# A change to a kernel

A Trainium2 kernel in raw Bass. Each change is traced through the code before it is run; then its result is given, and at the end why.

## The inputs

From the reference program:

~~~python
D_MODEL = 1024
BATCH = 1
SEQ = 512
DEPTH = 2
CHUNK = 64
Q_BLOCK = 128
EPS = 1e-6
MLA_HEADS = 6
MLA_Q_RANK = 256
MLA_KV_RANK = 128
MLA_NOPE = 64
MLA_ROPE = 32
MLA_V = 64
ROPE_THETA = 10000.0
DIFF_HEADS = 6
DIFF_QK = 32
DIFF_V = 2 * DIFF_QK
CH_HEADS = 4
CH_HD = 64
CH_LEFT = 8
CH_BAND = (CH_LEFT + 1) * CHUNK
REL_MAX = 256
N_REL = REL_MAX + CHUNK
MLA_WIDTH = MLA_HEADS * MLA_V
DIFF_WIDTH = DIFF_HEADS * DIFF_V
CH_WIDTH = CH_HEADS * CH_HD
MIX_WIDTH = MLA_WIDTH + DIFF_WIDTH + CH_WIDTH
IN_MLA = MLA_Q_RANK + MLA_KV_RANK + MLA_ROPE
IN_DIFF = 2 * DIFF_HEADS * 2 * DIFF_QK + DIFF_HEADS * DIFF_V
IN_CH = 3 * CH_WIDTH
IN_WIDTH = IN_MLA + IN_DIFF + IN_CH
D_FF = 2816
CONV_W = 3
DEPTH_2 = 1
N_HEADS_ATTN = 8
HEAD_DIM = 64
D_ATTN = N_HEADS_ATTN * HEAD_DIM
D_SSM = D_MODEL // 2
SSM_GROUP = 16
N_SSM_GROUPS = D_SSM // SSM_GROUP
SSM_STATE = 64
DT_MIN = 1e-3
DT_MAX = 1e-1
N_EXPERT_GROUPS = 4
EXPERTS_PER_GROUP = 8
TOP_K = 2
D_EXPERT = D_MODEL // 4
def setup_inputs(seed=0):
    out = dict(first_inputs(seed))
    for name, value in second_inputs(seed + 1).items():
        if name != "x":
            out[name + "_2"] = value
    return out
def setup_inputs(seed=0):
    import zlib
    import numpy as np
    out = dict(_drawn_inputs(seed))
    spreads = {}
    factors = {'mla_q_norm': 3.001,
     'mla_kv_norm': 2.957,
     'diff_norm': 3.172,
     'mla_out_norm': 2.887,
     'chunk_out_norm': 4.49,
     'norm_mix_g_2': 2.827,
     'q_norm_g_2': 7.855,
     'k_norm_g_2': 5.667,
     'ssm_A_re_2': 64.0,
     'ssm_B_im_2': 2.765,
     'ssm_C_re_2': 2.673,
     'b_router_group_2': 29.057,
     'b_router_expert_2': 8.0,
     'ssm_C_im_2': 2.835,
     'norm_ffn_g_2': 3.905}
    for name, (base, spread) in spreads.items():
        noise = np.random.default_rng([zlib.crc32(name.encode()), seed]).standard_normal(out[name].shape)
        drawn = base * np.exp(spread * noise) if base else spread * noise
        out[name] = __import__('jax').numpy.asarray(drawn.astype(out[name].dtype))
    for name, factor in factors.items():
        out[name] = (out[name] * factor).astype(out[name].dtype)
    return out
~~~

## The kernel

This version passes the check below. Parts that the changes do not touch are left out, as marked.

~~~python
import math
from contextlib import ExitStack
import concourse.bass as bass
from concourse import mybir
F32 = mybir.dt.float32
F32R = mybir.dt.float32r
I32 = mybir.dt.int32
ALU = mybir.AluOpType
ACT = mybir.ActivationFunctionType
AX_X = mybir.AxisListType.X
P = 128
T = 512
# ... lines 13 to 78 left out
for _u, (_k, _h, _m, _i) in enumerate(MAPS):
    if _m == 0:
        PBLOCKS.append([_k, _h, _i, [_u]])
    else:
        PBLOCKS[-1][3].append(_u)
# ... lines 84 to 88 left out
PAIR = 2 * NQ
PAIRS = HEADS // 2
assert all({PBLOCKS[t][0] for t in range(p * PAIR, p * PAIR + PAIR)} == {PBLOCKS[p * PAIR][0]} for p in range(PAIRS))
# ... lines 92 to 104 left out
def attention_order():
    order = [BETWEEN[-1]]
    scored = 0
    for t in range(NPB + VALUE_LAG + NQ):
        ahead = t | 1 if t < FIRST_MLA else t
        while scored < NMAPS and (t >= NPB or scored <= max(PBLOCKS[min(ahead, NPB - 1)][3])):
            order.append(("scores", scored))
            scored += 1
        pair, kc = divmod(t - VALUE_LAG - PAIR + 1, PAIR)
        if 0 <= pair < PAIRS and kc < NQ:
            order.append(("heads", pair, kc))
        if LAG <= t < NPB + LAG:
            order.append(("turn", t - LAG))
        if t in BETWEEN:
            order.append(BETWEEN[t])
# ... lines 120 to 167 left out
FH, FD = 8, 64
SSM = D // 2
SG, SC, SN = 32, 16, 64
ST = SG * SN // P
SPC = 2 * SC
YT = SSM // P
# ... lines 174 to 190 left out
for _name, _n in (("mix_norm", KD), ("ffn_norm", KD), ("q_gain", 1), ("k_gain", 1), ("b_forget", 1), ("d_skip", YT),
                  ("a_re", ST), ("a_im", ST), ("log_dt", ST), ("w_f", KD * FH), ("w_router", KD * NR), ("b_router", NR),
# ... lines 193 to 197 left out
MID_TILES = [("u", 2), ("u", 3)] + [("g", n) for n in range(YT * 2)] + [("v", b, c) for b in range(2) for c in range(2)]
MID_TILES += [("g", n) for n in range(YT * 2, YT * 4)]
MID_TILES += [("q", n) for n in range(4)] + [("k", n) for n in range(4)]
FIRST_QK = len(MID_TILES) - 8
MID_BLOCKS = len(MID_TILES) // 2
MID_OF_PAIR = [range(0, 2)] + [range(3 * p - 1, min(3 * p + 2, FIRST_QK)) for p in range(1, ST // 2)]
assert MID_OF_PAIR[-1][-1] == FIRST_QK - 1
B2_GLU = B2_MID + MID_BLOCKS
# ... lines 206 to 213 left out
REST_SPLIT = MID_SPLIT + MID_BLOCKS
RING0 = LAYERS * LAYER_BLOCKS // RING * 16
assert LAYERS * LAYER_BLOCKS % RING == 0
def attention2_order():
    order = []
    for t in range(FH * NQ + VALUE_LAG2 + NQ):
        if t < FH * NQ:
            order.append(("scores2", t))
        pair, kc = divmod(t - VALUE_LAG2 - PAIR + 1, PAIR)
        if 0 <= pair < FH // 2 and kc < NQ:
            order.append(("heads2", pair, kc))
        if LAG2 <= t < FH * NQ + LAG2:
            order.append(("turn2", t - LAG2))
    return order
def second_outputs():
    out = [("norm2", 0), ("norm2", 1)]
    out += [("u", 0), ("u", 1)]
    for pair in range(0, ST, 2):
        out += [("B", pair + s, part) for part in range(2) for s in range(2)]
        for j, i in enumerate(MID_OF_PAIR[pair // 2]):
# ... lines 234 to 244 stand in the diff
    out += [("glu", m) for m in range(1, YT)] + [("pssm", m) for m in range(KD)]
    out += attention2_order()
    out += [("pattn", m) for m in range(KD)] + [("w_out2", m) for m in range(KD)]
    out += [("norm2", 2)]
    out += [("router", c) for c in range(NQ)] + [("ht", n) for n in range(2 * NQ)]
    out += [("count", 0)] + [("rank", c) for c in range(NQ)] + [("lists", 0), ("experts", 0)]
    return out
SECOND_OUT = second_outputs()
PLACE2 = {name: n + 1 for n, name in enumerate(SECOND_OUT)}
SECOND0 = (LAYERS + 1) * PER_LAYER
def done2(*name):
    return SECOND0 + PLACE2[name]
def last_use2(n):
    if n == B2_U:
        return "u", 1
    if n < B2_GLU:
        return MID_TILES[2 * (n - B2_MID) + 1]
    if n < B2_PSSM:
        return "glu", YT - 1
# ... lines 264 to 276 left out
def build(nc, a, out):
    with ExitStack() as ctx:
# ... lines 279 to 308 left out
        extra = sb("extra", [P, (4 + 1 + 1 + EXTRA_PROBS) * T + P * NQ * (NQ + 1) // 2])
# ... lines 310 to 348 left out
        s5 = sb("s5", [P, 20, ST])
# ... lines 350 to 352 left out
        vpow = sb("vpow", [P, 9, 2, ST])
        (wf_split,) = second_names(("wf_split", [P, 2, KD * FH], F32R))
        wf_part = sb("wf_part", [P, 2, KD * FH])
        cmix_high = second_names(*[(f"cmix_high{n}", [P, T], F32R) for n in range(2)])
        cmix = [sb(f"cmix{n}", [P, ST * SPC]) for n in range(2)]
# ... lines 358 to 377 left out
        qa = part(FH * T).rearrange("p (h t) -> p h t", h=FH)
        ka = part(FH * T).rearrange("p (h t) -> p h t", h=FH)
        va = part(NQ * FH * FD).rearrange("p (c v) -> p c v", c=NQ)
        us = part(YT * T).rearrange("p (c t) -> p c t", c=YT)
        ys = part(YT * T).rearrange("p (c t) -> p c t", c=YT)
# ... lines 383 to 387 left out
        fg = [extra[:, 16 * T:17 * T], extra[:, 17 * T:18 * T], cmix[0][:], cmix[1][:], rt_tiles[0]]
# ... lines 389 to 391 left out
        qk_place = extra[:, 0:8 * T].rearrange("p (c t) -> p c t", c=8)
        qk_scale = extra[:, 8 * T:16 * T].rearrange("p (c t) -> p c t", c=8)
        us_high = us_split.rearrange("p (k t) -> p k t", k=YT)
# ... lines 395 to 402 left out
        w_part.append(h_flat[:, 0:SLOT])
        w_high.append(h_low_flat[:, 0:SLOT])
        part2 = [h_flat[:, 0:SLOT], ys.rearrange("p c t -> p (c t)"), h_flat[:, SLOT:2 * SLOT], extra[:, 0:SLOT]]
        high2 = [h_low_flat[:, 0:SLOT], ys_split, h_low_flat[:, SLOT:2 * SLOT], w2_first[0]]
        for n in range(BLOCKS_OUT2):
            lo = (1 - n % 2) * SLOT
            part2.append(h_flat[:, lo:lo + SLOT])
            high2.append(h_low_flat[:, lo:lo + SLOT])
# ... lines 411 to 426 left out
        bmat = extra[:, 16 * T:18 * T].rearrange("p (a c n) -> p a c n", a=YT, c=2)
        cmat = [v.rearrange("p (s c) -> p s c", s=ST) for v in (cmix[0][:], rt[:, 0:4].rearrange("p a c e -> p (a c e)"), cmix[1][:])]
# ... lines 429 to 442 left out
        powers_d = nc.dram_tensor("powers_d", [ST, P, 2 * T], F32, kind="Internal").ap()
# ... lines 444 to 446 left out
        bank = [ctx.enter_context(nc.psum_tensor(f"bank{b}", [P, T], F32)) for b in range(8)]
# ... lines 448 to 450 left out
        def c2(name, n=None):
            lo, hi = CON2[name]
            return con2[:, lo:hi] if n is None else con2[:, lo + n:lo + n + 1]
# ... lines 454 to 456 left out
        pe_done = sem("pe_done")
# ... lines 458 to 525 left out
        f_out = sem("f_out")
        f_step = sem("f_step")
        cum_in = sem("cum_in")
        qk_filled = sem("qk_filled")
        qk_raw = sem("qk_raw")
        qk_sq = sem("qk_sq")
        qk_log = sem("qk_log")
        qk_rst = sem("qk_rst")
        qk_norm = sem("qk_norm")
# ... lines 535 to 538 left out
        rotated = sem("rotated")
# ... lines 540 to 593 left out
        def _(sp):
# ... lines 595 to 643 left out
            def load2(n, src):
                if n >= RING:
                    sp.wait_ge(pe_done, done2(*last_use2(n - RING)))
# ... lines 647 to 653 left out
            sources.update({("g", 2 * n + 1): a["w2_g"][n] for n in range(2 * YT)})
            sources.update({("q", 2 * n + 1): a["w2_in"][2 + n] for n in range(2)})
            sources.update({("k", 2 * n + 1): a["w2_in"][4 + n] for n in range(2)})
            for b in range(MID_BLOCKS):
# ... lines 658 to 669 left out
            def load_expert(e):
# ... lines 671 to 673 left out
                elif slot == EXPERT_SLOTS:
# ... lines 675 to 679 left out
            sp.wait_ge(pe_done, done2("w_out2", KD - 1))
            load_expert(EARLY_EXPERTS + 1)
            sp.wait_ge(pe_done, done2("norm2", 2))
# ... lines 683 to 720 left out
        def _(pe):
            order = []
            def finish(ins, *name):
                order.append(name)
# ... lines 725 to 736 left out
            for l in range(LAYERS):
# ... lines 738 to 790 left out
                def up_tile(name, n):
# ... lines 792 to 799 left out
                    elif name == "uk":
# ... lines 801 to 811 left out
                for name in attention_order():
                    step, n = name[0], name[1]
                    if step == "scores":
# ... lines 815 to 819 left out
                        elif n == 0:
# ... lines 821 to 827 left out
                        elif kind == "diff":
# ... lines 829 to 836 left out
                    elif step == "token":
                        token_tile(*name[1:])
                    elif step in ("uq", "uk", "uv"):
                        up_tile(*name)
                    elif step == "turn":
# ... lines 842 to 854 left out
                    else:
                        kind, kc = PBLOCKS[PAIR * n][0], name[2]
                        o = bank[5]
                        if kc == 0:
                            pe.wait_ge(turned, l * NPB + PAIR * (n + 1))
# ... lines 860 to 907 left out
                def ffn_out(m, lo, hi):
# ... lines 909 to 921 left out
                    elif hi == JF:
# ... lines 923 to 950 left out
            def mid_tile(i):
                name, n = MID_TILES[i][0], B2_MID + i // 2
# ... lines 953 to 958 left out
                elif i < FIRST_QK + 2:
                    pe.wait_ge(g_out, i - 3)
                elif i >= FIRST_QK + 4:
                    pe.wait_ge(qk_raw, i - FIRST_QK - 3)
                if i >= FIRST_QK:
                    dst = bank[(0, 1, 6, 7)[(i - FIRST_QK) % 4]]
# ... lines 965 to 975 left out
                finish(ins, *MID_TILES[i])
            def state_outputs(pair):
                a_ = pair // 4
                pe.wait_ge(rotated, pair + 2)
                if pair % 4 == 0 and a_ >= 2:
                    pe.wait_ge(y_step, YSTEPS * (a_ - 2) + 1)
                for n in range(4):
                    for st in (pair, pair + 1):
                        r = st % 4 * SPC
                        ins = pe.matmul(bank[2 + a_ % 2][r:r + SPC, :], cmat[min(n, 2)][:, st, :], cs[st % 2][:, n, :],
                                        start=n == 0, stop=n == 3)
                        if n == 3:
                            finish(ins, "C", st)
            pe.wait_ge(b_copied, 1)
            pe.wait_ge(cmixed, 1)
            for pair in range(0, ST, 2):
                if pair:
                    pe.wait_ge(z_ready, 2 * pair)
                if pair % 4 == 0:
                    pe.wait_ge(u_out, pair // 4 + 1)
                for cc in range(2):
                    for st in (pair, pair + 1):
                        r = st % 4 * SPC
                        finish(pe.matmul(bank[4 + 2 * (st % 2) + cc][:], bmat[r:r + SPC, st // 4, cc, :], us[r:r + SPC, st // 4, :],
                                         start=True, stop=True), "B", st, cc)
                for j, i in enumerate(MID_OF_PAIR[pair // 2]):
# ... lines 1002 to 1008 stand in the diff
                    pe.wait_ge(f_out, 1)
                if t >= 2:
                    pe.wait_ge(qk_log, t - 1)
# ... lines 1012 to 1018 stand in the diff
                        pe.matmul(bank[4][0:FH, :], wf_split[:, 0, at], h2_high[:, k, :], start=k == 0, stop=False)
                        pe.matmul(bank[4][0:FH, :], wf_split[:, 0, at], h_low[:, k, :], start=False, stop=False)
                        ins = pe.matmul(bank[4][0:FH, :], wf_split[:, 1, at], h2_high[:, k, :], start=False, stop=k == KD - 1)
                    finish(ins, "f", 0)
                elif t >= 2:
                    qk_sum(t - 2)
            qk_sum(6)
            w = weights2(B2_GLU)
            for m in range(YT):
                if m == 0:
                    pe.wait_ge(gelued, YT)
                    pe.wait_ge(qk_raw, 8)
                if m == 1:
                    qk_sum(7)
                for k in range(YT):
                    ins = pe.matmul(bank[m if m < 2 else 4 + m][:], w[:, (m * YT + k) * P:(m * YT + k + 1) * P],
                                    ys[:, k, :], start=k == 0, stop=k == YT - 1)
# ... lines 1036 to 1041 left out
            for m in range(KD):
# ... lines 1043 to 1045 left out
                    pe.wait_ge(ssm_mixed, m - 1)
                for k in range(YT):
                    if m == 0:
                        pe.wait_ge(h_split, SSM_SPLIT + k + 1)
                    ins = three2(bank[m % 2][:], n, slice((m % 4 * YT + k) * P, (m % 4 * YT + k + 1) * P),
                                 h_low[:, 4 + k, :], us_high[:, k, :], k == 0, k == YT - 1)
                finish(ins, "pssm", m)
            for name in attention2_order():
                step, n = name[0], name[1]
                if step == "scores2":
                    hd, i = divmod(n, NQ)
                    nk = (i + 1) * P
                    s = bank[SCORE_BANKS[n % NSB]]
                    if n >= NSB:
# ... lines 1060 to 1067 stand in the diff
                    hd, i = divmod(n, NQ)
                    if n >= 2:
                        pe.wait_ge(turned2, n - 1)
                    pe.wait_ge(scaled2, n + 1)
                    for kc in range(i + 1):
                        ins = pe.transpose(bank[3 + n % 2][:, kc * P:(kc + 1) * P], probs2[:, n % PBUF2, kc * P:(kc + 1) * P], c("ident"))
                    finish(ins, "turn2", n)
                else:
                    kc = name[2]
                    if kc == 0:
                        pe.wait_ge(turned2, PAIR * (n + 1))
                        if n >= 2:
                            pe.wait_ge(head_out2, n - 1)
                    for s_ in range(2):
# ... lines 1082 to 1127 left out
            for tc in range(NQ):
                for j in range(tc + 1):
                    ins = pe.matmul(bank[1][:, tc * NE:(tc + 1) * NE], c("ones") if j < tc else c2("before"), rt[:, 4, j, :],
# ... lines 1131 to 1222 left out
            for tc in range(NQ):
                for hf in range(2):
                    if tc == NQ - 1:
                        pe.wait_ge(y_evac, more * 2 + 2 * STEPS)
                    elif tc == 1:
                        pe.wait_ge(hidden, more + STEPS)
                    elif tc == 2:
# ... lines 1230 to 1234 left out
        def _(pool):
# ... lines 1236 to 1278 left out
            for l in range(LAYERS):
# ... lines 1280 to 1289 left out
                with pool.Fori(l * (ST // LAYERS), (l + 1) * (ST // LAYERS)) as st:
# ... lines 1291 to 1293 left out
            pool.wait_ge(powers_out, 16 * ST)
# ... lines 1295 to 1297 left out
            for st in range(ST):
                pool.wait_ge(z_ready, 2 * (st + 1))
                pool.wait_ge(powers_in[st % 2], 16 * (st // 2 + 1))
                if st >= 2:
                    pool.wait_ge(pe_done, done2("C", st - 2))
# ... lines 1303 to 1306 left out
                pool.tensor_tensor(o[:, 3, :], w[:, 1, :], z[:, 0, :], ALU.mult).then_inc(rotated, 1)
                if st + 2 < ST:
                    pool.wait_ge(rotated, st + 1)
                    load_powers(st + 2)
            pool.wait_ge(pe_done, done2("k", 3))
# ... lines 1312 to 1316 left out
            pool.wait_ge(f_step, 8)
            pool.dma_start(qa[FD:FD + 1, :, :], fg[3][0:FH, :]).then_inc(cum_in, 16)
            pool.dma_start(ka[FD + 1:FD + 2, :, :], fg[4][0:FH, :]).then_inc(cum_in, 16)
            pool.wait_ge(gelued, YT)
            pool.memset(causal_row[:, 0:T - P], 0.0).then_inc(mask_made, 1)
            pool.tensor_copy(causal_row[:, T - P:T], c2("causal")).then_inc(mask_made, 1)
            for m_ in range(KD):
                pool.wait_ge(mix_step, m_ + 1)
                pool.tensor_tensor(gates[:, m_, :], gates[:, m_, :], gates[:, KD + m_, :], ALU.add).then_inc(mixed, 1)
            pool.wait_ge(pe_done, done2("w_out2", KD - 1))
# ... lines 1327 to 1369 left out
        def _(act):
            def root(i):
                act.activation(rstd[:, 0, :], bank[7][:], ACT.Ln, scale=1.0 / D, bias=c("eps")).then_inc(logs, 1)
                act.wait_ge(logs, i + 1)
                act.activation(rstd[:, 1, :], rstd[:, 0, :], ACT.Exp, scale=-0.5).then_inc(rstd_ready, 1)
            def square(i, k, part=0):
# ... lines 1376 to 1378 left out
                act.activation(pair[k % 2] if k else acc, x[:, k, :], ACT.Square, scale=c("final_norm", k) if part else 1.0)\
# ... lines 1380 to 1382 left out
            for k in range(KD):
                act.wait_ge(x_in[k * X_PARTS // KD], 16)
                act.activation(h[:, k, :], x[:, k, :], ACT.Square).then_inc(squares, 1)
            for l in range(LAYERS):
                def split_high(n, par_, words=SLOT):
                    act.wait_ge(w_lowered, n + (l * SPLITS + 1))
                    act.activation(w_high[par_][:, 0:words], w_part[par_][:, 0:words], ACT.Copy).then_inc(w_split, 1)
# ... lines 1390 to 1394 left out
                for k in range(KD):
                    act.wait_ge(h_lowered, l * (3 * KD) + (k + 1))
                    act.activation(h_high[:, k, :], h_part[:, k, :], ACT.Copy).then_inc(h_split, 1)
                act.wait_ge(lam_step, l * 5 + 2)
                act.activation(lam[:, 2:4], lam[:, 0:2], ACT.Exp).then_inc(lam_exp, 1)
                if l == 0:
                    act.wait_ge(con2_in, 16)
                    act.activation(s5[:, 15, :], c2("log_dt"), ACT.Exp).then_inc(s5_act, 1)
                for t in range(14):
# ... lines 1404 to 1412 left out
                    if t < 3:
                        act.activation(cqkv[:, t, :], bank[t % 4][:], ACT.Copy).then_inc(feature_out, 1)
                    elif t == 3:
                        act.wait_ge(roped, l * (MLA_H + 2) + 1)
                        act.activation(stat[:, 0, 0:1], c("eps"), ACT.Copy).then_inc(feature_out, 1)
                        act.wait_ge(feature_out, l * 14 + 3)
                        for k in range(3):
                            act.activation(sq3[:, k, :], cqkv[:, k, :], ACT.Square).then_inc(mla_squares, 1)
                    else:
                        scale = 1.0 if 7 <= t < 10 or t >= 12 else (c("diff_q", t - 4) if t < 7 else CH_SCALE)
                        dst = {4: 0, 5: 1, 6: 2, 7: 3, 8: 4, 9: 5, 10: 6, 11: 7, 12: 8, 13: 9}[t]
                        act.activation(qk[:, dst, :], bank[t % 4][:], ACT.Copy, scale=scale).then_inc(feature_out, 1)
                    if t % 2 and t < 13:
                        split_high((t + 3) // 2, (t + 3) // 2 % 2)
                def mla_roots():
                    act.wait_ge(pe_done, done(l, "sum_q", 0))
                    act.activation(tmp[2][:], bank[4][:], ACT.Ln, scale=1.0 / Q_RANK, bias=c("eps")).then_inc(mla_logs, 1)
                    act.wait_ge(pe_done, done(l, "sum_kv", 0))
                    act.activation(tmp[3][:], bank[3][:], ACT.Ln, scale=1.0 / KV_RANK, bias=c("eps")).then_inc(mla_logs, 1)
# ... lines 1432 to 1434 left out
                def up_copy(name, n):
                    act.wait_ge(pe_done, done(l, name, n))
                    if name == "uq":
                        act.activation(qm[0:NOPE, n, :], bank[6][0:NOPE, :], ACT.Copy, scale=MLA_SCALE).then_inc(uq_out, 1)
                    else:
                        act.activation(km[0:NOPE, n, :], bank[6][0:NOPE, :], ACT.Copy).then_inc(uq_out, 1)
                def turn(t):
                    kind, hd, i, maps = PBLOCKS[t]
                    act.wait_ge(pe_done, done(l, "turn", t))
                    pair = t // PAIR
                    if t == 0 and l:
                        act.wait_ge(x_parked, 16 * l)
                    if t == PAIR:
                        act.wait_ge(pe_done, done(l, "token", TOKEN_BLOCKS - 1, NQ - 1))
                    if t % PAIR == 0 and pair >= 2:
                        act.wait_ge(pe_done, done(l, "heads", pair - 2, NQ - 1))
                    act.activation(pt[pair % 2 * 2 + hd % 2][:, 0:i + 1, i * P:(i + 1) * P],
                                   bank[3 + t % 2][:, 0:(i + 1) * P].rearrange("p (c q) -> p c q", q=P),
                                   ACT.Copy).then_inc(turned, 1)
                copied = 0
                for u, (kind, hd, m, i) in enumerate(MAPS):
# ... lines 1456 to 1460 left out
                    act.activation(probs[u % PBUF][:, 0:nk], probs[u % PBUF][:, 0:nk], ACT.Exp, bias=stat[:, 0, u:u + 1],
# ... lines 1462 to 1466 left out
                    elif t == 2:
                        mla_roots()
                    elif t == 5:
# ... lines 1470 to 1477 left out
                for n, k in enumerate(TILE_OF_PAIR):
# ... lines 1479 to 1481 left out
                    act.activation(osq[:, k, :], h[:, k, :], ACT.Square).then_inc(out_squares, 1)
                split_high(BLOCKS_PROJ, 0)
                for n, (lo, hi) in enumerate(OUT_NORM_TILES):
                    act.wait_ge(pe_done, done(l, "out_norm", n))
                    width = 64 if hi == lo + 1 else (hi - lo) * P
                    act.activation(orst[n][:], bank[n][:], ACT.Ln, scale=1.0 / width, bias=c("eps")).then_inc(out_logs, 1)
# ... lines 1488 to 1491 left out
                for p, k in enumerate(TILE_ORDER[1]):
                    act.wait_ge(h_lowered, l * (3 * KD) + (KD + p + 1))
                    act.activation(h_high[:, k, :], h_part[:, k, :], ACT.Copy).then_inc(h_split, 1)
# ... lines 1495 to 1503 left out
                def conv_tap(j, par_, ready, free):
                    for s in range(2):
# ... lines 1506 to 1508 left out
                        act.activation(conv[2 * par_ + s], bank[2 * par_ + s][:], ACT.Identity,
                                       scale=conv_g(2, s, j), bias=conv_g(3, s, j)).then_inc(conv_base, 1)
# ... lines 1511 to 1519 left out
                for k in range(KD):
                    act.wait_ge(h_lowered, l * (3 * KD) + (2 * KD + k + 1))
                    act.activation(h_high[:, k, :], h_part[:, k, :], ACT.Copy).then_inc(h_split, 1)
# ... lines 1523 to 1533 left out
                def act_high_parts(lo, hi):
                    for n in range(lo, hi):
                        act.wait_ge(act_lowered, l * JF + (n + 1))
                        act.activation(act_high[n], act_part[n], ACT.Copy).then_inc(act_split, 1)
# ... lines 1538 to 1556 left out
                for m in range(KD):
                    if m < 2:
                        out_high(4 + m)
                    elif m + 1 < KD:
# ... lines 1561 to 1571 left out
            act.activation(bmat.rearrange("p a c n -> p (a c n)"), ring[B2_S % RING][:, 0:2 * ST * SPC], ACT.Copy).then_inc(b_copied, 1)
            act.wait_ge(w_lowered, F_SPLIT)
            act.activation(wf_split[:, 0, :], wf_part[:, 0, :], ACT.Copy).then_inc(w_split, 1)
            act.wait_ge(pe_done, done2("norm2", 0))
            act.activation(sum_tiles[0], bank[7][:], ACT.Ln, scale=1.0 / D, bias=c("eps")).then_inc(final_log, 1)
            act.wait_ge(final_log, 1)
            act.activation(sum_tiles[1], sum_tiles[0], ACT.Exp, scale=-1.0).then_inc(final_act, 1)
            act.activation(rstd[:, 1, :], sum_tiles[0], ACT.Exp, scale=-0.5).then_inc(final_act, 1)
            act.wait_ge(final_step, 1)
            act.activation(sum_tiles[1], sum_tiles[2], ACT.Ln, scale=1.0 / D, bias=c("eps")).then_inc(final_log, 1)
            act.wait_ge(final_log, 2)
            act.activation(sum_tiles[3], sum_tiles[1], ACT.Exp, scale=-0.5).then_inc(final_act, 1)
            def mid_weights(b):
                act.wait_ge(w_lowered, MID_SPLIT + b)
                act.activation(mid_high[b % 2][:], mid_part[b % 2], ACT.Copy).then_inc(w_split, 1)
            def gelu_sigmoid(a_):
                act.wait_ge(y_step, YSTEPS * a_ + YSTEPS)
                act.activation(y5[1], y5[1], ACT.Sigmoid, scale=2.0 * math.sqrt(2.0 / math.pi)).then_inc(y_sig, 1)
            def u_copy(t):
                act.wait_ge(pe_done, done2("u", t))
                act.activation(us[:, t, :], bank[t % 2][:], ACT.Copy).then_inc(u_out, 1)
# ... lines 1593 to 1607 stand in the diff
                else:
                    act.wait_ge(pe_done, done2(*MID_TILES[i]))
                    act.activation(va[:, 2 * half[0]:2 * half[0] + 2, n * 256:(n + 1) * 256],
                                   bank[i % 2][:].rearrange("p (c v) -> p c v", c=2), ACT.Copy).then_inc(g_out, 1)
                if i % 2:
# ... lines 1613 to 1636 stand in the diff
                    act.activation(fg[2][0:FH, :], fg[2][0:FH, :], ACT.Ln, bias=c("ones")[0:FH, 0:1]).then_inc(f_step, 1)
                if t >= 3:
                    qk_root(t - 3)
            for t in range(5, 8):
                qk_root(t)
            def weight_high2(n):
                act.wait_ge(w_lowered, REST_SPLIT + n)
                act.activation(high2[n][:], part2[n][:], ACT.Copy).then_inc(w_split, 1)
            def tile_high2(at, high, part_):
                act.wait_ge(h_lowered, at)
                act.activation(high, part_, ACT.Copy).then_inc(h_split, 1)
            def ssm_high(m):
                tile_high2(SSM_SPLIT + m + 1, h_low[:, 4 + m, :], h[:, 4 + m, :])
            weight_high2(0)
            for m in range(YT):
                act.wait_ge(pe_done, done2("glu", m))
# ... lines 1653 to 1655 left out
            ssm_high(YT - 1)
            weight_high2(1)
            act.preload_act_table_set("natural_log_exp_and_others")
            def turn2(t):
                hd, i = divmod(t, NQ)
                act.wait_ge(pe_done, done2("turn2", t))
                if t % PAIR == 0 and hd >= 4:
                    act.wait_ge(pe_done, done2("heads2", hd // 2 - 2, NQ - 1))
                if t == 0:
                    act.wait_ge(glued, YT)
                act.activation(ptb[hd % 4][:, 0:i + 1, i * P:(i + 1) * P],
                               bank[3 + t % 2][:, 0:(i + 1) * P].rearrange("p (c q) -> p c q", q=P), ACT.Copy).then_inc(turned2, 1)
            for u in range(FH * NQ):
                nk = (u % NQ + 1) * P
                act.wait_ge(maxed2, u + 1)
                act.activation(probs2[:, u % PBUF2, 0:nk], probs2[:, u % PBUF2, 0:nk], ACT.Exp, bias=stat[:, 0, u:u + 1],
# ... lines 1672 to 1676 left out
            for t in range(FH * NQ - LAG2, FH * NQ):
# ... lines 1678 to 1687 left out
            act.wait_ge(pe_done, done2("heads2", FH // 2 - 1, NQ - 1))
# ... lines 1689 to 1699 left out
            act.wait_ge(pe_done, done2("pattn", KD - 1))
# ... lines 1701 to 1707 left out
            act.wait_ge(pe_done, done2("norm2", 2))
            root(2 * LAYERS)
            for n in range(2 * NQ):
                act.wait_ge(pe_done, done2("ht", n))
                act.activation(ht[n // 2][:, n % 2 * T:(n % 2 + 1) * T], bank[4 + n % 4][:], ACT.Copy).then_inc(turned_out, 1)
# ... lines 1713 to 1715 left out
            def act_x_turn(p):
                for hf in range(2):
# ... lines 1718 to 1720 left out
                    act.activation(xgt[:, hf * T:(hf + 1) * T], bank[hf][:], ACT.Copy).then_inc(x_turned, 1)
# ... lines 1722 to 1735 left out
        def _(dve):
# ... lines 1737 to 1764 left out
            def s5_angles():
                dve.wait_ge(s5_act, 1)
                th, thc = s5ang[:, 0, :], s5ang[:, 1, :]
                s5_do(dve.tensor_tensor(th, c2("a_im"), s5[:, 15, :], ALU.mult))
                s5_do(dve.tensor_tensor(s5a[:, 0, :], c2("a_re"), s5[:, 15, :], ALU.mult))
# ... lines 1770 to 1801 left out
            def s5_factors():
# ... lines 1803 to 1806 left out
                s5_do(dve.tensor_tensor(s5b[:, 0, :], c2("a_re"), c2("a_re"), ALU.mult))
                s5_do(dve.tensor_tensor(s5b[:, 1, :], c2("a_im"), c2("a_im"), ALU.mult))
                s5_do(dve.tensor_tensor(s5den, s5b[:, 0, :], s5b[:, 1, :], ALU.add))
                s5_do(dve.reciprocal(s5den, s5den))
                s5_do(dve.tensor_tensor(s5b[:, 0, :], s5a[:, 0, :], c2("a_re"), ALU.mult))
                s5_do(dve.tensor_tensor(s5b[:, 1, :], s5a[:, 1, :], c2("a_im"), ALU.mult))
                s5_do(dve.tensor_tensor(s5cr, s5b[:, 0, :], s5b[:, 1, :], ALU.add))
                s5_do(dve.tensor_tensor(s5cr, s5cr, s5den, ALU.mult))
                s5_do(dve.tensor_tensor(s5b[:, 0, :], s5a[:, 1, :], c2("a_re"), ALU.mult))
                s5_do(dve.tensor_tensor(s5b[:, 1, :], s5a[:, 0, :], c2("a_im"), ALU.mult))
# ... lines 1817 to 1819 left out
                s5_do(dve.tensor_tensor(both_gains, c("final_norm"), c2("mix_norm"), ALU.mult))
                assert made[0] == S5_STEPS
            for l in range(LAYERS):
# ... lines 1823 to 1885 left out
                for n in range(4, FEATURE_BLOCKS + 1):
# ... lines 1887 to 1889 left out
                    elif l == 0 and n < FEATURE_BLOCKS:
# ... lines 1891 to 1926 left out
                def biased_minimum(u):
# ... lines 1928 to 1932 left out
                    if u == 0 and l:
                        dve.wait_ge(powers_out, l * (ST // LAYERS) * 16)
# ... lines 1935 to 1948 left out
                for t, (kind, _, _, maps) in enumerate(PBLOCKS):
# ... lines 1950 to 1958 left out
                    elif t == 4:
                        split_proj(BLOCKS_PROJ - 1)
                    elif t == 5:
# ... lines 1962 to 1971 left out
                    if t >= HEAD_EVAC and (t - HEAD_EVAC) % PAIR < t + 1 - first:
                        head_evac((t - HEAD_EVAC) // PAIR)
# ... lines 1974 to 1976 left out
                for n in range((NPB - 1 - HEAD_EVAC) // PAIR + 1, PAIRS):
# ... lines 1978 to 2067 left out
                for m in range(KD):
# ... lines 2069 to 2072 left out
                    elif m + 1 < KD:
# ... lines 2074 to 2079 left out
                    elif m + 1 < KD:
# ... lines 2081 to 2097 left out
            def split_mid(b):
                if b >= 2:
                    dve.wait_ge(pe_done, done2(*MID_TILES[2 * b - 3]))
                mask_block(B2_MID + b, mid_part[b % 2])
                lower_block(B2_MID + b, mid_part[b % 2], MID_SPLIT + b)
# ... lines 2103 to 2106 left out
            w_f = c2("w_f")
# ... lines 2108 to 2110 left out
            dve.tensor_scalar(s5[:, 16, 0:1], c2("q_gain"), FD ** -0.5, None, ALU.mult).then_inc(r_step, 1)
            dve.wait_ge(r_step, 1)
            def mix_c():
                slot = B2_S % RING
                dve.wait_ge(arrived[slot], RING0 + 16 * (B2_S // RING + 1))
                at = 2 * ST * SPC
                cre, cim = (ring[slot][:, at + n * ST * SPC:at + (n + 1) * ST * SPC].rearrange("p (s c) -> p s c", s=ST) for n in range(2))
                cr, ci, nci = (v.rearrange("p (s o) -> p s o", o=1).to_broadcast([P, ST, SPC]) for v in (s5cr, s5ci, s5nci))
# ... lines 2119 to 2128 left out
                dve.wait_ge(cmix_step, 6)
                dve.tensor_scalar(negative, straight, -1.0, None, ALU.mult).then_inc(cmixed, 1)
            mix_c()
            dve.wait_ge(final_act, 2)
            dve.wait_ge(pe_done, done2("norm2", 1))
            dve.tensor_tensor(sum_tiles[2], bank[6][:], sum_tiles[1], ALU.mult).then_inc(final_step, 1)
            dve.wait_ge(final_act, 3)
            dve.tensor_tensor(rstd[:, 0, :], rstd[:, 1, :], sum_tiles[3], ALU.mult).then_inc(final_step, 1)
            dve.wait_ge(final_step, 2)
            for k in range(KD + 1):
                if k < KD:
                    dve.scalar_tensor_tensor(h[:, k, :], x[:, k, :], both_gains[:, k:k + 1], rstd[:, 0, :], ALU.mult, ALU.mult)\
                       .then_inc(normed, 1)
                if k:
# ... lines 2143 to 2149 stand in the diff
                dve.wait_ge(powers_in[st % 2], 16 * (st // 2 + 1))
                if st >= 2:
                    dve.wait_ge(rotated, st - 1)
                dve.wait_ge(pe_done, done2("B", st, 1))
                dve.tensor_tensor(z[:, 0, :], w[:, 0, :], pre[:], ALU.mult).then_inc(z_step, 1)
                dve.tensor_tensor(z[:, 1, :], w[:, 0, :], pim[:], ALU.mult).then_inc(z_step, 1)
                dve.wait_ge(z_step, 6 * st + 2)
                dve.tensor_tensor(pim[:], w[:, 1, :], pim[:], ALU.mult).then_inc(z_step, 1)
                dve.tensor_tensor(pre[:], w[:, 1, :], pre[:], ALU.mult).then_inc(z_step, 1)
                dve.wait_ge(z_step, 6 * st + 3)
                dve.tensor_tensor(z[:, 0, :], z[:, 0, :], pim[:], ALU.add).then_inc(z_step, 1)
                dve.wait_ge(z_step, 6 * st + 4)
                dve.tensor_tensor(z[:, 1, :], z[:, 1, :], pre[:], ALU.subtract).then_inc(z_step, 1)
                decay = s5r[:, st:st + 1].to_broadcast([P, T])
# ... lines 2164 to 2170 stand in the diff
            def y_poly(a_):
                dve.wait_ge(pe_done, done2("C", 4 * a_ + 3))
                y = ys[:, a_, :]
                y_do(a_, 1, dve.scalar_tensor_tensor(y, us[:, a_, :], c2("d_skip", a_), bank[2 + a_ % 2][:], ALU.mult, ALU.add))
                y_do(a_, 2, dve.tensor_tensor(y5[0][:], y, y, ALU.mult))
                if a_:
                    dve.wait_ge(gelued, a_)
                y_do(a_, 3, dve.tensor_scalar(y5[0][:], y5[0][:], 0.044715, 1.0, ALU.mult, ALU.add))
                y_do(a_, 4, dve.tensor_tensor(y5[1], y5[0][:], y, ALU.mult))
            def y_gelu(a_):
                dve.wait_ge(y_sig, a_ + 1)
                dve.tensor_tensor(ys[:, a_, :], ys[:, a_, :], y5[1], ALU.mult).then_inc(gelued, 1)
            for st in range(ST):
# ... lines 2184 to 2190 stand in the diff
                if st >= 5 and st % 4 == 1:
# ... lines 2192 to 2207 stand in the diff
            dve.memset(fg[2][0:FH, :], 1.0).then_inc(f_step, 1)
            dve.wait_ge(f_step, 6)
            dve.tensor_tensor_scan(fg[3][0:FH, :], fg[2][0:FH, :], fg[0][0:FH, :], 0.0, ALU.mult, ALU.add).then_inc(f_step, 1)
            dve.wait_ge(f_step, 7)
            dve.tensor_scalar(fg[4][0:FH, :], fg[3][0:FH, :], -1.0, None, ALU.mult).then_inc(f_step, 1)
            split_mid(MID_BLOCKS - 1)
            def mask_weights2(n):
                mask_block(B2_PSSM + n, part2[n])
            def lower_weights2(n):
                lower_block(B2_PSSM + n, part2[n], REST_SPLIT + n)
            def normalise_qk(t, s_):
                dst = qa if t < 4 else ka
                gain = s5[:, 16, 0:1] if t < 4 else c2("k_gain")
                r = 64 * s_
                dve.wait_ge(qk_rst, t + 1)
                dve.scalar_tensor_tensor(dst[0:FD, 2 * (t % 4) + s_, :], qk_place[r:r + 64, t, :], gain[r:r + 64, :],
                                         qk_scale[r:r + 64, t, :], ALU.mult, ALU.mult).then_inc(qk_norm, 1)
            dve.wait_ge(pe_done, done2("k", 3))
# ... lines 2226 to 2233 stand in the diff
                split_tile2(SSM_SPLIT + m_ + 1, us[:, m_, :], h[:, 4 + m_, :], us_high[:, m_, :])
            mask_weights2(1)
            lower_weights2(1)
# ... lines 2237 to 2245 stand in the diff
                dve.reciprocal(stat[:, 1, u:u + 1], rsum[:, u:u + 1]).then_inc(inv2, 1)
                dve.wait_ge(inv2, u + 1)
                p0 = probs2[:, u % PBUF2, 0:nk]
                dve.tensor_scalar(p0, p0, stat[:, 1, u:u + 1], None, ALU.mult).then_inc(scaled2, 1)
            def head2(n):
                dve.wait_ge(pe_done, done2("heads2", n, NQ - 1))
                dve.tensor_copy(h[:, n, :], bank[5 + n % 2][:]).then_inc(head_out2, 1)
            for u in range(FH * NQ):
                nk = (u % NQ + 1) * P
                dve.wait_ge(pe_done, done2("scores2", u))
                if u == 0:
                    dve.wait_ge(mask_made, 2 * LAYERS + 2)
                if u >= PBUF2:
                    dve.wait_ge(pe_done, done2("turn2", u - PBUF2))
# ... lines 2260 to 2263 left out
                if u >= HEAD_EVAC2 and (u - HEAD_EVAC2) % PAIR == 0:
                    head2((u - HEAD_EVAC2) // PAIR)
                if u == PATTN_SPLIT:
                    mask_weights2(2)
                elif u == PATTN_SPLIT + 3:
                    lower_weights2(2)
            scale2(FH * NQ - 1)
# ... lines 2271 to 2273 left out
            for n in range((FH * NQ - 1 - HEAD_EVAC2) // PAIR + 1, FH // 2):
                head2(n)
                if n == FH // 2 - 2:
                    for k in range(n + 1):
                        split_attn(k)
            split_attn(FH // 2 - 1)
            mask_weights2(3)
            lower_weights2(3)
            def split_mixed(m_):
                dve.wait_ge(mixed, m_ + 1)
                split_tile2(MIXED_SPLIT + m_ + 1, gates[:, m_, :], gates[:, KD + m_, :], mixed_both[:, m_, :])
            for m_ in range(KD):
                dve.wait_ge(pe_done, done2("pattn", m_))
                if m_ == 0:
                    dve.wait_ge(ssm_mixed, KD)
                dve.tensor_tensor(gates[:, m_, :], gates[:, m_, :], bank[m_ % 2][:], ALU.mult).then_inc(mix_step, 1)
                if m_:
                    split_mixed(m_ - 1)
                if m_ == 3:
# ... lines 2293 to 2297 left out
            for m_ in range(KD):
                dve.scalar_tensor_tensor(x[:, m_, :], x[:, m_, :], c("final_norm", m_), rstd[:, 1, :], ALU.mult, ALU.mult)\
                   .then_inc(normed, 1)
                dve.wait_ge(normed, (2 * LAYERS + 1) * KD + m_ + 1)
                dve.wait_ge(pe_done, done2("w_out2", m_))
                dve.tensor_tensor(x[:, m_, :], x[:, m_, :], bank[2 + m_ % 2][:], ALU.add).then_inc(x_added2, 1)
                if m_ in (1, 3):
                    mask_weights2(6 + m_ // 2)
                    lower_weights2(6 + m_ // 2)
                if m_ >= 2:
                    add_square(FFN2, m_ - 1)
            normalise(2 * LAYERS, h, lambda k: c2("ffn_norm", k))
# ... lines 2310 to 2316 left out
            falling = c2("falling").rearrange("p (o e) -> p o e", o=1).to_broadcast([P, NQ, NE])
# ... lines 2318 to 2322 left out
            for tc in range(NQ):
                dve.wait_ge(pe_done, done2("router", tc))
                made[0] += 1
                dve.tensor_tensor(logits[:, tc, :], bank[tc][:, 0:NR], c2("b_router"), ALU.add).then_inc(r_step, 1)
# ... lines 2327 to 2347 left out
            dve.wait_ge(pe_done, done2("count", 0))
            base = c2("base").rearrange("p (o e) -> p o e", o=1).to_broadcast([P, NQ, NE])
# ... lines 2350 to 2357 left out
            r_do(dve.tensor_tensor(ends[:, 4, :], ends[:, 4, :], c2("base"), ALU.subtract))
            over = ends[:, 4, :].rearrange("p (o e) -> p o e", o=1).to_broadcast([P, NQ, NE])
            dve.wait_ge(pe_done, done2("rank", NQ - 1))
# ... lines 2361 to 2375 left out
            rows = c2("index").rearrange("p (o r) -> p o r", o=1).to_broadcast([P, 2 * NQ, P])
            columns = c2("index")[:, 0:LISTS].rearrange("p (o r) -> p o r", o=1).to_broadcast([P, 2 * NQ, LISTS])
# ... lines 2378 to 2383 left out
            dve.tensor_tensor(in_pair, in_pair, each(c2("place"), LISTS), ALU.mult).then_inc(chosen_at, 1)
            r_do(dve.tensor_scalar(ends[:, 5, :], ends[:, 3, :], c2("partition"), None, ALU.is_le))
# ... lines 2386 to 2388 left out
            r_do(dve.tensor_copy(more_i[:, 1, :], c2("more_at")[0:1, :]))
            dve.wait_ge(pe_done, done2("lists", 0))
            r_do(dve.tensor_scalar(pad[:], bank[2][:, 0:LISTS], 0.0, c2("spare"), ALU.is_equal, ALU.mult))
            r_do(dve.scalar_tensor_tensor(scatter_list[:], bank[2][:, 0:LISTS], -1.0, pad[:], ALU.add, ALU.add))
            dve.tensor_scalar(gather_list[:], scatter_list[:], 1, None, ALU.logical_shift_right).then_inc(listed, 1)
            dve.wait_ge(pe_done, done2("experts", 0))
# ... lines 2395 to 2407 left out
            def dve_y(p):
                for hf in range(2):
# ... lines 2410 to 2412 left out
                    elif p == STEPS - 1:
                        dve.wait_ge(y_out[0], STEPS // 2 * 16)
                    elif p >= 2:
# ... lines 2416 to 2439 left out
HEAD_EVAC = VALUE_LAG + PAIR + NQ
GELU_AT = [7, 13, 19]
HEAD_EVAC2 = VALUE_LAG2 + PAIR + NQ
# ... lines 2443 to 2447 left out
def layout(inputs):
# ... lines 2449 to 2537 left out
    con2[:FH, CON2["b_forget"][0]] = two("b_forget")
# ... lines 2539 to 2543 left out
    fcol = 3 * FH * FD
    put2("w_f", tiles(w2[:, fcol:fcol + FH], FH))
# ... lines 2546 to 2558 left out
    ucol = fcol + FH
# ... lines 2560 to 2562 left out
    a["w2_g"] = np.stack([tiles(w2[:, gcol + 256 * n:gcol + 256 * n + 256], 256) for n in range(2 * YT)])
    b_part = np.zeros((P, YT, 2, P), f)
    c_part = np.zeros((P, 2, ST, SPC), f)
    for gi in range(SG):
        st, half_ = divmod(gi, 2)
# ... lines 2568 to 2579 left out
    rest = square(two("w_glu"), YT) + square(two("w_proj_ssm"), 4) + square(two("w_proj_attn"), 4)
# ... lines 2581 to 2598 left out
~~~

## The check

Each version is built for the chip and then run in the instruction-level simulator with its race detector on. The run must end, and the outputs must be finite and agree with the reference within bounds. A version can fail by a data race, a semaphore race, a deadlock, NaN or inf, wrong values, a read of memory that it has not written, or a refusal by the build. The simulator fills memory that was never written with NaN and refuses most reads of bytes that still belong to an earlier tile.

## Change 1, to the kernel above

~~~diff
--- before.py
+++ after.py
@@ -234,11 +234,10 @@
             out.append(MID_TILES[i])
             if j == 0 and pair:
                 out += [("C", pair - 2), ("C", pair - 1)]
-    out += [("C", ST - 2), ("C", ST - 1)]
     for t in range(8):
         out.append(MID_TILES[FIRST_QK + t])
-        if t == 0:
-            out.append(("f", 0))
+        if t == 1:
+            out += [("C", ST - 2), ("C", ST - 1), ("f", 0)]
         elif t >= 2:
             out.append(("qk_sum", t - 2))
     out += [("qk_sum", 6), ("glu", 0), ("qk_sum", 7)]
@@ -1002,7 +1001,6 @@
                     mid_tile(i)
                     if j == 0 and pair:
                         state_outputs(pair - 2)
-            state_outputs(ST - 2)
             def qk_sum(t):
                 pe.wait_ge(qk_sq, t + 1)
                 if t == 0:
@@ -1012,7 +1010,8 @@
                 finish(pe.matmul(bank[4 + t % 2][:], c("block64"), qk_scale[:, t, :], start=True, stop=True), "qk_sum", t)
             for t in range(8):
                 mid_tile(FIRST_QK + t)
-                if t == 0:
+                if t == 1:
+                    state_outputs(ST - 2)
                     pe.wait_ge(w_split, F_SPLIT)
                     for k in range(KD):
                         at = slice(k * FH, (k + 1) * FH)
@@ -1060,8 +1059,9 @@
                         pe.wait_ge(maxed2, n - NSB + 1)
                     elif n == 0:
                         pe.wait_ge(ssm_mixed, KD)
-                        pe.wait_ge(qk_norm, 16)
                         pe.wait_ge(cum_in, 32)
+                    if n % PAIR == 0:
+                        pe.wait_ge(qk_norm, 4 * (n // PAIR + 1))
                     finish(pe.matmul(s[:, 0:nk], qa[:, hd, i * P:(i + 1) * P], ka[:, hd, 0:nk], start=True, stop=True),
                            "scores2", n)
                 elif step == "turn2":
@@ -1593,15 +1593,16 @@
             for k in range(KD):
                 act.wait_ge(h_lowered, H2_SPLITS + k + 1)
                 act.activation(h2_high[:, k, :], h2_part[:, k, :], ACT.Copy).then_inc(h_split, 1)
-            mid_weights(0)
             u_copy(0)
             u_copy(1)
-            mid_weights(1)
+            mid_weights(0)
             act.wait_ge(powers_out, 16 * ST)
             for i in range(FIRST_QK):
                 name, n, *half = MID_TILES[i]
                 if name == "u":
                     u_copy(n)
+                    if n == 2:
+                        mid_weights(1)
                 elif name == "g":
                     act.wait_ge(pe_done, done2("g", n))
                     act.activation(gates[:, n, :], bank[i % 2][:], ACT.Sigmoid).then_inc(g_out, 1)
@@ -1613,24 +1614,34 @@
                     mid_weights((i + 3) // 2)
                 if i in GELU_AT:
                     gelu_sigmoid(GELU_AT.index(i))
+            def qk_copy(t):
+                act.wait_ge(pe_done, done2(*MID_TILES[FIRST_QK + t]))
+                act.activation(qk_place[:, t, :], bank[(0, 1, 6, 7)[t % 4]][:], ACT.Copy).then_inc(qk_raw, 1)
+            def qk_square(t):
+                act.wait_ge(qk_raw, t + 1)
+                act.activation(qk_scale[:, t, :], qk_place[:, t, :], ACT.Square).then_inc(qk_sq, 1)
+            act.wait_ge(rotated, ST)
+            qk_copy(0)
+            qk_copy(1)
             gelu_sigmoid(YT - 1)
+            mid_weights(MID_BLOCKS - 2)
             act.preload_act_table_set("natural_log_exp_and_others")
+            act.wait_ge(pe_done, done2("C", ST - 1))
+            qk_square(0)
+            qk_square(1)
             def qk_root(t):
                 act.wait_ge(pe_done, done2("qk_sum", t))
                 act.activation(qk_scale[:, t, :], bank[4 + t % 2][:], ACT.Ln, scale=1.0 / FD, bias=c("eps")).then_inc(qk_log, 1)
                 act.wait_ge(qk_log, t + 1)
                 act.activation(qk_scale[:, t, :], qk_scale[:, t, :], ACT.Exp, scale=-0.5).then_inc(qk_rst, 1)
-            for t in range(8):
-                act.wait_ge(pe_done, done2(*MID_TILES[FIRST_QK + t]))
-                act.activation(qk_place[:, t, :], bank[(0, 1, 6, 7)[t % 4]][:], ACT.Copy).then_inc(qk_raw, 1)
-                act.wait_ge(qk_raw, t + 1)
-                act.activation(qk_scale[:, t, :], qk_place[:, t, :], ACT.Square).then_inc(qk_sq, 1)
-                if t in (1, 3):
-                    mid_weights(MID_BLOCKS - 2 + t // 2)
-                if t == 0:
-                    act.wait_ge(pe_done, done2("f", 0))
-                    act.activation(fg[0][0:FH, :], bank[4][0:FH, :], ACT.Identity, bias=c2("b_forget")[0:FH, :]).then_inc(f_out, 1)
-                elif t == 1:
+            act.wait_ge(pe_done, done2("f", 0))
+            act.activation(fg[0][0:FH, :], bank[4][0:FH, :], ACT.Identity, bias=c2("b_forget")[0:FH, :]).then_inc(f_out, 1)
+            for t in range(2, 8):
+                qk_copy(t)
+                qk_square(t)
+                if t == 3:
+                    mid_weights(MID_BLOCKS - 1)
+                if t == 2:
                     act.wait_ge(f_step, 2)
                     act.activation(fg[2][0:FH, :], fg[1][0:FH, :], ACT.Exp, scale=-1.0).then_inc(f_step, 1)
                     act.wait_ge(f_step, 3)
@@ -2143,7 +2154,6 @@
                     dve.wait_ge(normed, 2 * LAYERS * KD + k)
                     split_tile2(H2_SPLITS + k, h[:, k - 1, :], h2_part[:, k - 1, :], h_low[:, k - 1, :])
             split_mid(0)
-            split_mid(1)
             def scan(st):
                 w, z = wtab[st % 2], zs[st % 2]
                 pre, pim = bank[4 + 2 * (st % 2)], bank[5 + 2 * (st % 2)]
@@ -2164,7 +2174,7 @@
                 for k in range(2):
                     dve.wait_ge(z_step, 6 * st + 5 + k)
                     dve.tensor_tensor_scan(z[:, k, :], decay, z[:, k, :], 0.0, ALU.mult, ALU.add).then_inc(z_ready, 1)
-            next_mid = [2]
+            next_mid = [1]
             def y_do(a_, k, ins):
                 ins.then_inc(y_step, 1)
                 dve.wait_ge(y_step, YSTEPS * a_ + k)
@@ -2184,7 +2194,7 @@
                 if st and st % 2 == 0:
                     split_mid(next_mid[0])
                     next_mid[0] += 1
-                elif st in (5, 9, 13):
+                elif st in (1, 5, 9, 13):
                     split_mid(next_mid[0])
                     next_mid[0] += 1
                 scan(st)
@@ -2192,16 +2202,16 @@
                     y_poly(st // 4 - 1)
                 if st >= 6 and st % 4 == 2:
                     y_gelu(st // 4 - 1)
-            y_poly(YT - 1)
             split_mid(next_mid[0])
             assert next_mid[0] == MID_BLOCKS - 3
+            y_poly(YT - 1)
+            split_mid(MID_BLOCKS - 2)
             y_gelu(YT - 1)
             dve.wait_ge(f_out, 1)
             dve.tensor_scalar(fg[1][0:FH, :], fg[0][0:FH, :], -1.0, None, ALU.mult).then_inc(f_step, 1)
             dve.wait_ge(f_step, 1)
             dve.tensor_tensor(fg[1][0:FH, :], fg[0][0:FH, :], fg[1][0:FH, :], ALU.max).then_inc(f_step, 1)
             dve.tensor_scalar(fg[0][0:FH, :], fg[0][0:FH, :], 0.0, None, ALU.min)
-            split_mid(MID_BLOCKS - 2)
             dve.wait_ge(f_step, 4)
             dve.tensor_tensor(fg[0][0:FH, :], fg[0][0:FH, :], fg[2][0:FH, :], ALU.subtract).then_inc(f_step, 1)
             dve.wait_ge(f_step, 5)
@@ -2226,8 +2236,6 @@
             mask_weights2(0)
             lower_weights2(0)
             for m_ in range(YT):
-                normalise_qk(m_, 0)
-                normalise_qk(m_, 1)
                 dve.wait_ge(glu_sig, m_ + 1)
                 dve.tensor_tensor(us[:, m_, :], ys[:, m_, :], us[:, m_, :], ALU.mult).then_inc(glued, 1)
                 dve.wait_ge(glued, m_ + 1)
@@ -2237,9 +2245,8 @@
             for m_ in range(KD):
                 dve.wait_ge(pe_done, done2("pssm", m_))
                 dve.tensor_tensor(gates[:, KD + m_, :], gates[:, KD + m_, :], bank[m_ % 2][:], ALU.mult).then_inc(ssm_mixed, 1)
-                if m_ < 4:
-                    normalise_qk(4 + m_, 0)
-                    normalise_qk(4 + m_, 1)
+                normalise_qk(m_ % 2 * 4 + m_ // 2, 0)
+                normalise_qk(m_ % 2 * 4 + m_ // 2, 1)
             def scale2(u):
                 nk = (u % NQ + 1) * P
                 dve.wait_ge(exped2, u + 1)
~~~

### Trace

1. The diff in order.
- `second_outputs`: `("C", 14)`, `("C", 15)` and `("f", 0)` now stand after q/k tile t=1.
- PE: `state_outputs(ST - 2)` and the f matmuls move to t==1 (banks 3, 4).
- PE scores2: one `qk_norm` wait of 16 becomes 4, 8, 12, 16 at n%PAIR==0.
- ACT: `mid_weights(0)` goes after the u copies, and `mid_weights(1)` after `u_copy(2)`.
- ACT: `qk_copy` and `qk_square` are split out. Copies 0 and 1 precede the last sigmoid behind `rotated` 16; squares 0 and 1 follow C 15. `mid_weights(13)` comes earlier.
- DVE: `split_mid(1)` moves to st==1, `y_poly(3)` after `split_mid(12)`, and `split_mid(13)` before `y_gelu(3)`.
- DVE: `normalise_qk` moves entirely into the pssm loop, in order 0,4,1,5,2,6,3,7.

2. Constants. MID_TILES has 2+8+4+8+8 = 30 entries, so FIRST_QK = 22 and MID_BLOCKS = 15. ST = 32*64/128 = 16, YT = 4, KD = 8, PAIR = 8.

3. Does PE's order match PLACE2? PE issues tile 22, then tile 23, then C14 and C15 (each finished at n==3), then f, then tile 24, qk_sum 0, tile 25, qk_sum 1 and so on. The list gives q0, q1, C14, C15, f, q2, qk_sum 0. They match, so each `done2` count still names its own instruction.

4. DVE split sequence. `next_mid` starts at 1: st=1 takes block 1, 2→2, 4→3, 5→4, 6→5, 8→6, 9→7, 10→8, 12→9, 13→10, 14→11. Then `split_mid(12)` runs, and the assert wants 15-3 = 12, which holds. After it come 13 and 14. `w_lowered` is therefore still raised in block order, and on ACT `w_split` rises for blocks 0, 1, 2..12, 13, 14.

5. Can the start deadlock? ACT does `u_copy(0)`, `u_copy(1)`, then `mid_weights(0)`, whose split DVE makes before any scan. PE issues B 0 and 1 after `u_out` 1, then tiles 0 and 1 from block 0. DVE needs B(0,1) for `scan(0)`, then splits block 1. ACT copies u 2 after tile 0, then takes block 1. At i=1 it takes block 2, and DVE's `split_mid(2)` at st=2 waits for tile 1. PE's pair 2 waits for `z_ready` 4, from scans 0 and 1, and its tiles 2 to 4 use blocks 1 and 2. DVE at st=4 waits for tile 3, which needs nothing later. No cycle.

6. Middle trip: st=9 splits block 7 and waits for tile 11. Tiles 11 to 13 belong to pair 8, whose B's wait for `z_ready` 16 (scans 0..7) and `u_out` 3. That runs.

7. The tail. Tile 22 goes to bank 0 after `g_out` 19, the increment of tile 20. Tile 23 goes to bank 1 after `g_out` 20. ACT has made both before it reaches `rotated`. Pool's 16th `rotated` needs `z_ready` 32 and C13, and PE issued C13 within pair 14. Then ACT copies tiles 22 and 23. PE's `state_outputs(14)` waits for the same `rotated` 16. DVE does `split_mid(12)` (tile 21), `y_poly(3)` (C15), `split_mid(13)` (tile 23) and `y_gelu(3)`. ACT does sigmoid 3 (`y_step`), block 13, waits for C15, makes the squares and takes f. No wait points backwards.

8. Are weight buffers overwritten too soon? `mid_weights(13)` overwrites `mid_high[1]`, last used by tiles 22 and 23; `qk_copy(1)` before it waits for tile 23. `mid_weights(14)` overwrites `mid_high[0]`, used by tiles 24 and 25, and follows `qk_copy(3)`. `mid_part[1]` for block 13 is guarded by `done2(*MID_TILES[23])`, which implies that ACT's copy of block 11 happened.

9. Banks. Tiles 24 and 25 enter banks 6 and 7 with no wait of their own. Scan 15 reads those banks; PE's earlier `rotated` 16 implies `z_ready` 32, and the scan steps that raise it follow the bank reads. Bank 4 for f is covered the same way for scan 14. `qk_sum(0)` in bank 4 waits for `f_out`. Tile 26 in bank 0 waits for `qk_raw` 1.

10. The f chain. ACT raises `f_out`, DVE raises `f_step` to 1 and 2, and ACT at t==2 does the Exp (3) and the Ln (4). DVE continues through 8, then splits block 14 after tile 25. ACT wants block 14 only at t==3, after copying tile 25. PE's tile 25 needs block 12 and `qk_sum(0)` needs `qk_sq` 1, both present. `qk_sum(2)` needs `qk_log` 1, from root 0 at ACT's t=3; `qk_sum(3)` needs log 2, from t=4. `fg[0]` and `fg[1]` lie on `bmat`, and `fg[2]` on `cmix[0]`. Their writers all follow f, which PE runs after C15, and the Trainium skill's TensorE page says matmuls complete in program order.

11. Do `qk_copy(0)` and `qk_copy(1)` strike live bytes? They write `extra[:, 0:2*T]` while PE may still read `cs` for C14 and C15. Where `cs`, `wtab` and `zs` lie is in left-out lines. Tables and z (2 x 2T each) fill 8T, and `cs` (2 x 4T) fills 8T. The squares into 8T:16T wait for C15 while the copies into 0:8T wait for `rotated`, which would suit tables and z below and `cs` above. Nothing printed contradicts this, nor proves it.

12. Does `y5` suffer? `y_gelu(3)` reading `y5[1]` was already unordered with `qk_copy(0)` in the passing version, whose ACT went on right after its sigmoid, so those bytes are disjoint. `y5[0]` is written as a tensor with `[:]`; its place is not printed.

13. Late `normalise_qk`. Index `m_ % 2 * 4 + m_ // 2` for m_=0..7 gives 0,4,1,5,2,6,3,7, all eight once. After pair p the count is 4(p+1), covering q tile p and k tile 4+p, heads 2p and 2p+1. scores2 n = 8p to 8p+7 read exactly those heads, and n = 8p waits for 4(p+1). `qk_norm` rises only from DVE, so no other increment can meet the wait. At n=0 `ssm_mixed` 8 is also awaited, and 14 norms precede it on DVE.

14. Do `qk_place` and `qk_scale` survive until then? `part2[1]` is `ys`, and `part2[0]` and `part2[2]` are in `h_flat`. `part2[3]` is `extra[:, 0:SLOT]`, but `mask_weights2(3)` comes after all heads. `us_high`'s storage is left out. Tiles 4 to 7 were already read after those writes. Causal-row writes on Pool wait for `gelued`, not for the norms, and were unordered with the old norms too. `probs2` is written by DVE after the norms, and `ptb` behind turn2.

15. Operands are the old ones under helper names: ACT reads PSUM and writes fp32 SBUF, nothing new for an engine.

16. The riskiest access is the early `qk_copy(0)` into `extra` beside C14 and C15; `act.wait_ge(rotated, ST)` closes it if tables and z lie there. Second is the late read of q tiles 0 to 3. Every count and order that can be traced closes, so the forecast is a pass, with the unseen layout as the remaining doubt.

Verdict before the run: it passes the check (chance of passing: 82 in 100).

### Result

The version failed with a data race.

~~~text
RaceCondition: Single-core race (core 0)
READ(extra) without proper synchronization with prior op WRITE(extra) which is DVE instruction #1635, but this READ is only synchronized with DVE instructions through #1634.
Prior Instruction I-16854 : DVE TensorScalarPtr out=[dt.float32@extra_set+8192:[[9472, 8], [1, 512]]] in=[dt.float32@extra_set+8192:[[9472, 8], [1, 512]], 0] op0=AluOpType.min reverse0=False op1=AluOpType.bypass reverse1=False apply_transpose=False is_tensor_scalar_addr=False is_scalar_tensor_tensor=False is_tensor_tensor_scan=False negate_second_output=False 
Current Instruction I-16856 : DVE TensorTensor wait:S[f_step]>=4 out=[dt.float32@extra_set+8192:[[9472, 8], [1, 512]]] in=[dt.float32@extra_set+8192:[[9472, 8], [1, 512]], dt.float32@cmix0_set:[[512, 8], [1, 512]]] op=AluOpType.subtract  update:S[f_step]++1
~~~

## Trying a fix

The message names two DVE instructions on `extra` at offset 8192, which is `fg[0]` at `extra[:, 16 * T:17 * T]`. I-16854, the minimum with 0.0, is the write; I-16856, the subtract, reads it. The minimum carries no `then_inc`. The subtract's `f_step` 4 counts only the negate, the max, and ACT's Exp and Ln, all independent of the minimum. Change 1 took `split_mid(MID_BLOCKS - 2)` from between the two; its left-out waits on later DVE work likely ordered them. A repair must order write and read, or remove the intermediate write. An added increment on the minimum would shift every later `f_step` count, and moving the split back would undo the change. One `scalar_tensor_tensor` computing `min(fg[0], 0) - fg[2]` needs neither. The other printed `fg` steps wait for their producers.

~~~diff
--- before.py
+++ after.py
@@ -2212,7 +2212,6 @@
             dve.wait_ge(f_step, 1)
             dve.tensor_tensor(fg[1][0:FH, :], fg[0][0:FH, :], fg[1][0:FH, :], ALU.max).then_inc(f_step, 1)
-            dve.tensor_scalar(fg[0][0:FH, :], fg[0][0:FH, :], 0.0, None, ALU.min)
             dve.wait_ge(f_step, 4)
-            dve.tensor_tensor(fg[0][0:FH, :], fg[0][0:FH, :], fg[2][0:FH, :], ALU.subtract).then_inc(f_step, 1)
+            dve.scalar_tensor_tensor(fg[0][0:FH, :], fg[0][0:FH, :], 0.0, fg[2][0:FH, :], ALU.min, ALU.subtract).then_inc(f_step, 1)
             dve.wait_ge(f_step, 5)
             dve.memset(fg[2][0:FH, :], 1.0).then_inc(f_step, 1)
~~~

The fused instruction reads `fg[0]` as ACT wrote it, under `f_out` 1, and `fg[2]` under `f_step` 4; the max that read `fg[0]` is counted there too. All `f_step` counts stay 1 to 8, and the operand order keeps the old sign. Both inputs start at partition 0. The remaining risk is a fault that this one hid, chiefly in the late `normalise_qk` reads, whose buffers' full layout is left out. A pass is likely. Chance of passing: 86 in 100.

The patched version passed the check.

The run confirms that the race is gone; it was not run on a chip. The patch cures the fault: no intermediate write remains to be ordered. It gives up nothing of the change and adds no wait. "its left-out waits on later DVE work likely ordered them" was a guess; a printed link ran through ACT. "would shift every later `f_step` count" holds only for an increment added to `f_step`: a separate semaphore, raised by the minimum and awaited before the subtract, would leave those counts alone. "moving the split back would undo the change" was also wrong: it would take back that one move, and done alone it would deadlock, since ACT now raises `f_out` only after `mid_weights(MID_BLOCKS - 2)`, which waits for that split, while DVE would wait for `f_out` before making it.

## Why change 1 failed

The deciding rule is that a VectorE read after a VectorE write needs a wait or an explicit drain; the need for synchronization is in the message and on the Trainium skill's VectorE page, whose measured stale reads are of consecutive ops. Before the change, ACT's `mid_weights(MID_BLOCKS - 2)` at t==1 awaited the split's `w_lowered`, raised after the min, before Exp and Ln. Two ACTIVATEs lie between min and subtract, so a chip would probably read fresh data, by timing alone (not run).

The trace in hindsight. Step 10 went wrong. It counted `f_step` 1, 2, 3, 4 and "DVE continues through 8", but never asked which DVE instruction each value proves. Step 1 noted `split_mid(13)` going before `y_gelu(3)` but not that it left the gap before `dve.wait_ge(f_step, 4)`. Steps 4, 7 and 8 tested only the moved block's own order, progress and buffers.

The kernel and the diff print what is needed, except the body of `lower_block`, from whose name and arguments the rise of `w_lowered` is read: the unsignalled min, the deleted line below it, and the old ACT loop, where `if t in (1, 3):` with its `mid_weights` call precedes the Exp and Ln at t==1. Listing what the removed block carried would have shown that ACT's `w_lowered` wait had been the only printed link from the min to `f_step` 4.

Step 16 then repeated the miss: "Every count and order that can be traced closes" was false, and the access it ranked riskiest was not the one that failed. The simulator and its race detector accepted the patched version, which differs from the failing one only in the min and the subtract. That clears the early `qk_copy` of step 11 as far as the detector sees, though the layout itself stays unprinted.

To carry over. When a block with its own increments is moved out from between an instruction that signals nothing and a later wait on the same engine, check whether that wait still proves the unsignalled instruction, including links that ran through another engine's wait on the moved block.
